# Bidirectional state-space block with adaptive normalization and convolutional gated feed-forward

A Trainium2 kernel in Tile, and a series of changes to it. Each change is traced through the code, then its result is given.

The kernel normalizes 256 prompt and 1024 sample tokens, projects them with split high and low weight parts in `mm3`, and runs a chunked bidirectional state-space scan in chunks of 128 tokens. `ssd_pass1` walks the chunks backward and stores the state that enters each chunk, where there is one, to `s.sbd`; `ssd_pass2` walks forward, reloads those states and accumulates the output in the PSUM tile `yp`. `wout` mixes the scan output with the gated short-convolution output, and `up_group` and `down` run the feed-forward part over two token blocks in six groups. Tiles come from tagged pools whose slots rotate; a slot is reused only after every access of its earlier tile, and semaphores generated from the tracked reads and writes order the engines. Pools `con`, `wst`, `hsp`, `cv`, `xy` and `sd` share SBUF in the first phase, and `sd` closes before the later pools open.

## The inputs

The reference program's inputs, by name, type and shape:

~~~text
x_prompt: float32 [1, 256, 1024]
x_sample: float32 [1, 1024, 1024]
state_ssd_fwd: float32 [1, 1, 8, 64, 128]
state_ssd_bwd: float32 [1, 1, 8, 64, 128]
c: float32 [1, 1024]
c_ctx: float32 [1024]
g_norm1: float32 [1, 1024]
g_norm2: float32 [1, 1024]
w_ada: float32 [1, 1024, 6144]
b_ada: float32 [1, 6144]
w_in: float32 [1, 1024, 3088]
w_conv_short: float32 [1, 3, 512]
w_conv_ssd: float32 [1, 3, 1024]
b_conv_ssd: float32 [1, 1024]
dt_bias: float32 [1, 2, 8]
a_log: float32 [1, 2, 8]
d_skip: float32 [1, 8]
g_ssd_norm: float32 [1, 512]
w_out: float32 [1, 1024, 1024]
w_up: float32 [1, 1024, 5632]
w_ffn_conv: float32 [1, 3, 3, 5632]
b_ffn_conv: float32 [1, 5632]
w_down: float32 [1, 2816, 1024]
g_final: float32 [1024]
~~~

## The kernel

This version passes the check below.

~~~python
import numpy as np
import concourse.bass as bass
import concourse.tile as tile
from concourse import mybir
F32 = mybir.dt.float32
F32R = mybir.dt.float32r
AF = mybir.ActivationFunctionType
ALU = mybir.AluOpType
PSUM = bass.MemoryType.PSUM
DRAM = bass.MemoryType.DRAM
P = 128
D = 1024
KT = D // P
TP, TS = 256, 1024
TT = TP + TS
L = 128
NH = 8
HD = 64
N_IN = 24
N_FF = 22
GW = 64
EPS = 1e-6
TA = TP + 7 * GW
TB = TT - TA
OA = TP + 6 * GW
OB = TT - OA
GROUPS = [4, 4, 4, 4, 3, 3]
_SM = [("g1", 8), ("g2", 8), ("gf", 8), ("wcs", 12), ("wcx", 24), ("bcx", 8), ("dsk", 4),
       ("gsd", 4), ("wff", 44 * 9), ("bff", 44), ("bada", 48), ("cc", 16)]
def _sm_offsets():
    out, o = {}, 0
    for n, w in _SM:
        out[n] = (o, o + w)
        o += w
    return out, o
SMO, SMW = _sm_offsets()
class Norm:
    pass
def body(nc, tc, A):
    cnt = [0]
    def T(pool, shape, tag, bufs, dt=F32):
        cnt[0] += 1
        return pool.tile(list(shape), dt, tag=tag, bufs=bufs, name=f"{tag}_{cnt[0]}")
    def open_pool(name, side="left", **kw):
        g = tc.tile_pool(name=name, bufs=1, side=side, **kw)
        return g, g.__enter__()
    def close_pool(g):
        g.__exit__(None, None, None)
    act = nc.scalar.activation
    V = nc.vector
    dma = nc.sync.dma_start
    def tt(out, a, b, op, eng=None):
        (eng or V).tensor_tensor(out=out, in0=a, in1=b, op=op)
    def stt(out, a, s, b, op0, op1):
        V.scalar_tensor_tensor(out=out, in0=a, scalar=s, in1=b, op0=op0, op1=op1)
    def ts(out, a, s1, s2, op0, op1):
        V.tensor_scalar(out=out, in0=a, scalar1=s1, scalar2=s2, op0=op0, op1=op1)
    g_dr, dr = open_pool("dr", space=DRAM)
    g_con, con = open_pool("con")
    g_wst, wst = open_pool("wst")
    sm = T(con, [P, SMW], "sm", 1)
    dma(sm, A["sm"])
    def smv(n):
        a, b = SMO[n]
        return sm[:, a:b]
    cst = T(con, [P, 128 + 40], "cst", 1)
    dma(cst, A["cst"][:, : 128 + 40])
    ident = cst[:, 0:128]
    sel = cst[:, 128:168]
    rows = T(con, [40, 2], "rows", 1)
    dma(rows, A["rows"])
    ones = T(con, [P, P], "ones", 1)
    V.memset(ones, 1.0)
    epsc = T(con, [P, 1], "epsc", 1)
    V.memset(epsc, EPS)
    arow = T(con, [40, 1], "arow", 1)
    act(arow, rows[:, 0:1], AF.Exp)
    ts(arow, arow, -1.0, None, ALU.mult, ALU.bypass)
    sc = T(con, [P, KT, 32], "sc", 1)
    V.memset(sc, 0.0)
    act(sc[:, :, 0:2], smv("cc").rearrange("p (k v) -> p k v", v=2), AF.Silu)
    mod = T(con, [P, 48, 2], "mod", 1)
    aff = T(con, [P, 2, KT, 2], "aff", 1)
    g_hs, hsp = open_pool("hsp", side="right")
    g_cv, cv = open_pool("cv", side="right")
    g_xy, xy = open_pool("xy", side="right")
    g_sd, sd = open_pool("sd")
    g_ps, ps = open_pool("ps1", space=PSUM)
    mask = T(sd, [P, 2, L], "mask", 1)
    dma(mask, A["cst"][:, 168:168 + 256].rearrange("p (a l) -> p a l", a=2))
    def pacc():
        return T(ps, [P, 1024], "acc", 2)
    def psa():
        return T(ps, [P, 512], "sa", 3)
    def wload(src, lo_eng):
        raw = T(wst, [P, KT, P], "raw", 2)
        dma(raw, src)
        hi = T(wst, [P, KT, P], "whi", 3, F32R)
        act(hi, raw, AF.Copy)
        lo = T(wst, [P, KT, P], "wlo", 3, F32R)
        tt(lo, raw, hi.bitcast(F32), ALU.subtract, lo_eng)
        return hi, lo
    def mm3(outs, wh, wl, n):
        for k in range(n):
            for o, rh, rl in outs:
                nc.tensor.matmul(o, wh[:, k, :], rh(k), start=k == 0, stop=False)
            for o, rh, rl in outs:
                nc.tensor.matmul(o, wh[:, k, :], rl(k), start=False, stop=False)
            for o, rh, rl in outs:
                nc.tensor.matmul(o, wl[:, k, :], rh(k), start=False, stop=k == n - 1)
    def ada(cc):
        pt = [psa(), psa()]
        for k in range(KT):
            w = T(wst, [P, 1024], "raw", 2)
            dma(w, A["w_ada"][k * P:(k + 1) * P, cc * 1024:(cc + 1) * 1024])
            q = 32 * (k % 4)
            for i in range(2):
                nc.tensor.matmul(pt[i][q:q + 32, :], sc[:, k, :], w[:, i * 512:(i + 1) * 512],
                                 start=k < 4, stop=k >= 4, skip_group_check=True,
                                 tile_position=(0, q))
        for i in range(2):
            s = T(cv, [P, 1024], "cv", 4)
            act(s[:, 0:512], pt[i], AF.Copy)
            tp = psa()
            for b in range(4):
                nc.tensor.transpose(tp[:, b * P:(b + 1) * P], s[:, b * P:(b + 1) * P], ident)
            b0 = cc * 8 + i * 4
            V.tensor_reduce(out=mod[:, b0:b0 + 4, :],
                            in_=tp.rearrange("p (b g v) -> p b v g", b=4, g=4)[:, :, 0:2, :],
                            axis=mybir.AxisListType.X, op=ALU.add)
            tt(mod[:, b0:b0 + 4, :], mod[:, b0:b0 + 4, :],
               smv("bada")[:, b0:b0 + 4].unsqueeze(2).broadcast_to([P, 4, 2]), ALU.add)
    def make_aff(i, blk, g):
        stt(aff[:, i], mod[:, blk * 8:(blk + 1) * 8, :], 1.0,
            smv(g).unsqueeze(2).broadcast_to([P, KT, 2]), ALU.add, ALU.mult)
    def col(blk, k, v):
        return mod[:, blk * 8 + k, v:v + 1]
    def rstd(out, acc_ap, n, psf, width):
        pp = psf()
        for a in range(0, n, 512):
            b = min(n, a + 512)
            nc.tensor.matmul(pp[:, a:b], ones, acc_ap[:, a:b], start=True, stop=True)
        act(out, pp[:, 0:n], AF.Ln, scale=1.0 / width, bias=epsc)
        act(out, out, AF.Exp, scale=-0.5)
    xT = A["xT"]
    xp = [T(cv, [P, 4, TP], "xl", 2) for _ in range(2)]
    for q in range(2):
        dma(xp[q], xT[:, 4 * q:4 * q + 4, 0:TP])
    ada(0)
    ada(1)
    accp = T(cv, [P, 4, TP], "cv", 4)
    sqp = T(cv, [P, 4, TP], "cv", 4)
    act(accp, xp[0], AF.Square)
    act(sqp, xp[1], AF.Square)
    tt(accp, accp, sqp, ALU.add)
    tt(accp[:, 0:2], accp[:, 0:2], accp[:, 2:4], ALU.add)
    tt(accp[:, 0], accp[:, 0], accp[:, 1], ALU.add)
    rp = T(cv, [P, TP], "cv", 4)
    rstd(rp, accp[:, 0], TP, psa, D)
    make_aff(0, 1, "g1")
    hp_hi = [T(sd, [P, 4, TP], "bc", 4, F32R) for _ in range(2)]
    hp_lo = [T(sd, [P, 4, TP], "bc", 4, F32R) for _ in range(2)]
    for q in range(2):
        tt(xp[q], xp[q], rp.unsqueeze(1).broadcast_to([P, 4, TP]), ALU.mult)
        for i in range(4):
            k = 4 * q + i
            act(hp_hi[q][:, i], xp[q][:, i], AF.Identity, scale=aff[:, 0, k, 0:1], bias=col(0, k, 0))
            ts(xp[q][:, i], xp[q][:, i], aff[:, 0, k, 0:1], col(0, k, 0), ALU.mult, ALU.add)
        tt(hp_lo[q], xp[q], hp_hi[q].bitcast(F32), ALU.subtract)
    def norm1_sample():
        acc = T(cv, [P, TS], "cv", 4)
        for k in range(KT):
            x = T(cv, [P, TS], "xl", 2)
            dma(x, xT[:, k, TP:TT])
            if k == 0:
                act(acc, x, AF.Square)
            else:
                s = T(cv, [P, TS], "cv", 4)
                act(s, x, AF.Square)
                tt(acc, acc, s, ALU.add)
        r = T(cv, [P, TS], "cv", 4)
        rstd(r, acc, TS, pacc, D)
        his, los = [], []
        for k in range(KT):
            x = T(cv, [P, TS], "xl", 2)
            dma(x, xT[:, k, TP:TT])
            tt(x, x, r, ALU.mult)
            hi = T(hsp, [P, TS], "h", 16, F32R)
            act(hi, x, AF.Identity, scale=aff[:, 0, k, 1:2], bias=col(0, k, 1))
            ts(x, x, aff[:, 0, k, 1:2], col(0, k, 1), ALU.mult, ALU.add)
            lo = T(hsp, [P, TS], "h", 16, F32R)
            tt(lo, x, hi.bitcast(F32), ALU.subtract)
            his.append(hi)
            los.append(lo)
        return his, los
    class S:
        pass
    sets = []
    for name, t0, n, v in (("p", 0, TP, 0), ("s", TP, TS, 1)):
        s = S()
        s.name, s.t0, s.T, s.v, s.nc = name, t0, n, v, n // L
        s.chunks = [(a, min(a + 512, n)) for a in range(0, n, 512)]
        s.csd = T(dr, [2, 2, 4, n], f"csd{name}", 1)
        s.sbd = T(dr, [s.nc, P, 512], f"sbd{name}", 1)
        sets.append(s)
    SP, SS = sets
    oad = T(dr, [4, 2, P, TT], "oad", 1)
    zd = T(dr, [4, P, TT], "zd", 1)
    wdt = T(sd, [P, KT, 32], "wdt", 1)
    V.memset(wdt, 0.0)
    dma(wdt[:, :, 0:16], A["w_dt"])
    def proj(s, m, lo_eng):
        wh, wl = wload(A["w_in"][m], lo_eng)
        pp = pacc()
        outs = []
        for a, b in s.chunks:
            outs.append((pp[:, a:b], (lambda k, a=a, b=b: s.hi(k)[:, a:b]),
                         (lambda k, a=a, b=b: s.lo(k)[:, a:b])))
        mm3(outs, wh, wl, KT)
        return pp[:, 0:s.T]
    def conv1d_sb(out, u, w, n):
        stt(out[:, 1:n], u[:, 0:n - 1], w[0], out[:, 1:n], ALU.mult, ALU.add)
        stt(out[:, 0:n - 1], u[:, 1:n], w[2], out[:, 0:n - 1], ALU.mult, ALU.add)
    def xbc(s, i, out, lo_eng):
        pp = proj(s, 16 + i, lo_eng)
        w = [smv("wcx")[:, i * 3 + t:i * 3 + t + 1] for t in range(3)]
        act(out, pp, AF.Identity, scale=w[1], bias=smv("bcx")[:, i:i + 1])
        conv1d_sb(out, pp, w, s.T)
        act(out, out, AF.Silu)
    def zproj(s, j, lo_eng):
        pp = proj(s, 12 + j, lo_eng)
        z = T(cv, [P, s.T], "xl", 2)
        act(z, pp, AF.Silu)
        dma(zd[j, :, s.t0:s.t0 + s.T], z)
    def outa(s, j, lo_eng):
        n = s.T
        w = [smv("wcs")[:, j * 3 + t:j * 3 + t + 1] for t in range(3)]
        p1 = proj(s, j, lo_eng)
        u = T(cv, [P, n], "cv", 4)
        act(u, p1, AF.Copy)
        p2 = proj(s, 8 + j, lo_eng)
        tt(u, p2, u, ALU.mult)
        v = T(cv, [P, n], "cv", 4)
        act(v, u, AF.Copy, scale=w[1])
        conv1d_sb(v, u, w, n)
        p3 = proj(s, 4 + j, lo_eng)
        tt(v, p3, v, ALU.mult)
        hi = T(cv, [P, n], "xl", 2, F32R)
        act(hi, v, AF.Copy)
        lo = T(cv, [P, n], "xl", 2, F32R)
        tt(lo, v, hi.bitcast(F32), ALU.subtract)
        dma(oad[j, 0, :, s.t0:s.t0 + n], hi.bitcast(F32))
        dma(oad[j, 1, :, s.t0:s.t0 + n], lo.bitcast(F32))
    def dtstage(s):
        n = s.T
        pd = pacc()
        for k in range(KT):
            q = 32 * (k % 4)
            for part, src in enumerate((s.hi, s.lo)):
                for a, b in s.chunks:
                    nc.tensor.matmul(pd[q:q + 32, a:b], wdt[:, k, :], src(k)[:, a:b].bitcast(F32),
                                     start=k < 4 and part == 0, stop=k >= 4 and part == 1,
                                     skip_group_check=True, tile_position=(0, q))
        d4 = T(cv, [P, n], "cv", 4)
        act(d4, pd[:, 0:n], AF.Copy)
        p2 = pacc()
        for a, b in s.chunks:
            nc.tensor.matmul(p2[0:40, a:b], sel, d4[:, a:b], start=True, stop=True)
        v = T(cv, [40, n], "cv", 4)
        act(v, p2[0:40, 0:n], AF.Identity, bias=rows[:, 1:2])
        u = T(cv, [40, n], "cv", 4)
        stt(u, v, -1.0, v, ALU.mult, ALU.min)
        act(u, u, AF.Exp)
        w = T(cv, [40, n], "xl", 2)
        V.tensor_scalar(out=w, in0=u, scalar1=1.0, scalar2=None, op0=ALU.add)
        lw = T(cv, [40, n], "xl", 2)
        act(lw, w, AF.Ln)
        stt(u, w, -1.0, u, ALU.add, ALU.subtract)
        act(w, lw, AF.Exp, scale=-1.0)
        tt(u, u, w, ALU.mult)
        tt(lw, lw, u, ALU.subtract)
        stt(v, v, 0.0, lw, ALU.max, ALU.add)
        da = T(cv, [40, n], "cv", 4)
        V.tensor_scalar(out=da, in0=v, scalar1=arow, scalar2=None, op0=ALU.mult)
        rm = T(cv, [40, n], "cv", 4)
        rm3 = rm.rearrange("p (c l) -> p c l", l=L)
        V.memset(rm, 1.0)
        V.memset(rm3[0:32, :, 0:1], 0.0)
        V.memset(rm3[32:40, :, L - 1:L], 0.0)
        cs = T(cv, [40, n], "xl", 2)
        V.tensor_tensor_scan(out=cs, data0=rm, data1=da, initial=0.0, op0=ALU.mult, op1=ALU.add)
        V.tensor_tensor_scan(out=cs[32:40, ::-1], data0=rm[32:40, ::-1], data1=da[32:40, ::-1],
                             initial=0.0, op0=ALU.mult, op1=ALU.add)
        dma(s.csd[:, 0], cs[0:8, :])
        dma(s.csd[:, 1], cs[32:40, :])
        V.tensor_scalar(out=v, in0=v, scalar1=1e-37, scalar2=None, op0=ALU.max)
        act(v, v, AF.Ln)
        tt(v, v, cs, ALU.subtract)
        ce = T(sd, [40, s.nc], f"ce{s.name}", 1)
        cs3 = cs.rearrange("p (c l) -> p c l", l=L)
        V.tensor_copy(ce[0:32, :], cs3[0:32, :, L - 1])
        V.tensor_copy(ce[32:40, :], cs3[32:40, :, 0])
        e2 = T(cv, [40, n], "xl", 2)
        tt(e2.rearrange("p (c l) -> p c l", l=L), v.rearrange("p (c l) -> p c l", l=L),
           ce.unsqueeze(2).broadcast_to([40, s.nc, L]), ALU.add)
        act(e2, e2, AF.Exp)
        s.tok = T(sd, [P, s.nc, 2, 40], f"tok{s.name}", 1)
        for c0 in range(0, s.nc, 4):
            cn = min(4, s.nc - c0)
            tp = psa()
            for c in range(cn):
                for i, src in enumerate((v, e2)):
                    o = (c * 2 + i) * 40
                    nc.tensor.transpose(tp[:, o:o + 40], src[:, (c0 + c) * L:(c0 + c + 1) * L],
                                        ident[0:40, 0:40])
            act(s.tok[:, c0:c0 + cn].rearrange("p c i r -> p (c i r)"), tp[:, 0:cn * 80], AF.Copy)
        dg = T(cv, [40, 8, 40], "cv", 4)
        for i in range(s.nc):
            V.tensor_scalar(out=dg[:, i, :], in0=ident[0:40, 0:40], scalar1=ce[:, i:i + 1],
                            scalar2=None, op0=ALU.mult)
        pdx = psa()
        nc.tensor.matmul(pdx[:, 0:s.nc * 40], ones[0:40, :],
                         dg[:, 0:s.nc].rearrange("p c r -> p (c r)"), start=True, stop=True)
        s.dec = T(sd, [P, s.nc, 40], f"dec{s.name}", 1)
        act(s.dec.rearrange("p c r -> p (c r)"), pdx[:, 0:s.nc * 40], AF.Exp)
    def tok_major(s, c, want_raw, r0):
        cl = slice(c * L, (c + 1) * L)
        xt = psa()
        for j in range(4):
            nc.tensor.transpose(xt[:, j * P:(j + 1) * P], s.X[j][:, cl], ident)
        bt = psa()
        for g in range(2):
            nc.tensor.transpose(bt[:, g * P:(g + 1) * P], s.B[g][:, cl], ident)
        btok = T(sd, [P, 2, P], "btok", 2)
        act(btok.rearrange("p g n -> p (g n)"), bt[:, 0:256], AF.Copy)
        xd = T(sd, [P, 512], "xd", 3)
        tt(xd.rearrange("p (h q) -> p h q", q=HD), xt.rearrange("p (h q) -> p h q", q=HD),
           s.tok[:, c, 1, r0:r0 + 8].unsqueeze(2).broadcast_to([P, NH, HD]), ALU.mult)
        xtok = None
        if want_raw:
            xtok = T(sd, [P, 512], "xd", 3)
            act(xtok, xt, AF.Copy)
        return btok, xd, xtok
    def state_step(s, c, st, btok, xd, r0, tag):
        ad = psa()
        for g in range(2):
            nc.tensor.matmul(ad[:, g * 256:(g + 1) * 256], btok[:, g, :],
                             xd[:, g * 256:(g + 1) * 256], start=True, stop=True)
        new = T(sd, [P, 512], tag, 3 if tag == "sb" else 2)
        if st is None:
            act(new, ad, AF.Copy)
        else:
            tt(new.rearrange("p (h q) -> p h q", q=HD), st.rearrange("p (h q) -> p h q", q=HD),
               s.dec[:, c, r0:r0 + 8].unsqueeze(2).broadcast_to([P, NH, HD]), ALU.mult)
            tt(new, ad, new, ALU.add)
        return new
    def ssd_pass1(s):
        if s.name == "s":
            st = T(sd, [P, 512], "sb", 3)
            dma(st, A["st"][:, 1])
        else:
            st = None
        for c in range(s.nc - 1, -1, -1):
            if st is not None:
                dma(s.sbd[c], st)
            if c == 0 and s.name == "s":
                break
            btok, xd, _ = tok_major(s, c, False, 32)
            st = state_step(s, c, st, btok, xd, 32, "sb")
        if s.name == "p":
            dma(A["o_stb"], st)
    def ssd_pass2(s):
        if s.name == "s":
            sf = T(sd, [P, 512], "sfw", 2)
            dma(sf, A["st"][:, 0])
        else:
            sf = None
        for c in range(s.nc):
            cl = slice(c * L, (c + 1) * L)
            has_b = not (s.name == "p" and c == s.nc - 1)
            if has_b:
                sb = T(sd, [P, 512], "sb", 3)
                dma(sb, s.sbd[c])
            btok, xd, xtok = tok_major(s, c, True, 0)
            gt = psa()
            for g in range(2):
                nc.tensor.matmul(gt[:, g * P:(g + 1) * P], s.B[g][:, cl], s.C[g][:, cl],
                                 start=True, stop=True)
            yp = T(ps, [P, 4, L], "yp", 1)
            for g in range(2):
                csb = T(sd, [P, 8, L], "csb", 2)
                dma(csb, s.csd[g].rearrange("a h l -> (a h) l")[:, cl].unsqueeze(0)
                    .broadcast_to([P, 8, L]))
                wm = T(sd, [P, 8, L], "wm", 2)
                tt(wm.rearrange("p (a h) l -> p a h l", a=2), csb.rearrange("p (a h) l -> p a h l", a=2),
                   mask.unsqueeze(2).broadcast_to([P, 2, 4, L]), ALU.add)
                for a in range(2):
                    for h in range(4):
                        r = 32 * a + 4 * g + h
                        act(wm[:, a * 4 + h, :], wm[:, a * 4 + h, :], AF.Exp,
                            bias=s.tok[:, c, 0, r:r + 1])
                act(csb, csb, AF.Exp)
                tt(wm[:, 0:4, :], wm[:, 0:4, :], wm[:, 4:8, :], ALU.add)
                tt(wm[:, 0:4, :], gt[:, g * P:(g + 1) * P].unsqueeze(1).broadcast_to([P, 4, L]),
                   wm[:, 0:4, :], ALU.mult)
                tt(csb, csb, s.C[g][:, cl].unsqueeze(1).broadcast_to([P, 8, L]), ALU.mult)
                for hh in range(4):
                    h = 4 * g + hh
                    o = yp[64 * (h % 2):64 * (h % 2) + 64, h // 2, :]
                    mms = [(xtok, wm[:, hh, :])]
                    if sf is not None:
                        mms.append((sf, csb[:, hh, :]))
                    if has_b:
                        mms.append((sb, csb[:, 4 + hh, :]))
                    for i, (lt, rr) in enumerate(mms):
                        nc.tensor.matmul(o, lt[:, h * HD:(h + 1) * HD], rr, start=i == 0,
                                         stop=i == len(mms) - 1, tile_position=(0, 64 * (h % 2)))
            for j in range(4):
                stt(s.X[j][:, cl], s.X[j][:, cl], smv("dsk")[:, j:j + 1], yp[:, j, :],
                    ALU.mult, ALU.add)
            if c < s.nc - 1 or s.name == "p":
                sf = state_step(s, c, sf, btok, xd, 0, "sfw")
        if s.name == "p":
            dma(A["o_stf"], sf)
    PV, PG = nc.vector, nc.gpsimd
    SP.hi = lambda k: hp_hi[k // 4][:, k % 4]
    SP.lo = lambda k: hp_lo[k // 4][:, k % 4]
    SP.X = [T(xy, [P, TP], "xp", 4) for _ in range(4)]
    bcp = [T(sd, [P, TP], "bcp", 4) for _ in range(4)]
    SP.B, SP.C = bcp[0:2], bcp[2:4]
    dtstage(SP)
    for i in range(8):
        xbc(SP, i, (SP.X + bcp)[i], PG)
    hs_hi, hs_lo = norm1_sample()
    for j in range(4):
        zproj(SP, j, PG)
    for j in range(4):
        outa(SP, j, PG)
    SS.hi = lambda k: hs_hi[k]
    SS.lo = lambda k: hs_lo[k]
    dtstage(SS)
    ssd_pass1(SP)
    ssd_pass2(SP)
    SS.X = [T(xy, [P, TS], "xs", 4) for _ in range(4)]
    bcs = [T(sd, [P, TS], "bc", 4) for _ in range(4)]
    SS.B, SS.C = bcs[0:2], bcs[2:4]
    for i in range(8):
        xbc(SS, i, (SS.X + bcs)[i], PV)
    for j in range(4):
        zproj(SS, j, PV)
    ssd_pass1(SS)
    ssd_pass2(SS)
    close_pool(g_sd)
    g_ya, ya = open_pool("ya")
    g_yb, yb = open_pool("yb")
    mya = [[T(ya, [P, TA], "ya", 8, F32R) for _ in range(2)] for _ in range(4)]
    myb = [[T(yb, [P, OB], "yb", 8, F32R) for _ in range(2)] for _ in range(4)]
    for s in sets:
        n = s.T
        acc = T(cv, [P, n], "cv", 4)
        for j in range(4):
            z = T(cv, [P, n], "xl", 2)
            dma(z, zd[j, :, s.t0:s.t0 + n])
            tt(s.X[j], s.X[j], z, ALU.mult)
            if j == 0:
                act(acc, s.X[j], AF.Square)
            else:
                q = T(cv, [P, n], "cv", 4)
                act(q, s.X[j], AF.Square)
                tt(acc, acc, q, ALU.add)
        r = T(cv, [P, n], "cv", 4)
        rstd(r, acc, n, pacc, 512)
        for j in range(4):
            y = s.X[j]
            stt(y, y, smv("gsd")[:, j:j + 1], r, ALU.mult, ALU.mult)
            parts = [(0, n, mya, s.t0)] if s.name == "p" else \
                [(0, TA - TP, mya, TP), (TA - TP, TS, myb, 0)]
            for a, b, dst, o in parts:
                hi = dst[j][0][:, o:o + b - a]
                act(hi, y[:, a:b], AF.Copy)
                tt(dst[j][1][:, o:o + b - a], y[:, a:b], hi.bitcast(F32), ALU.subtract)
    close_pool(g_xy)
    for j in range(4):
        outa(SS, j, PV)
        ada(2 + j)
    make_aff(1, 4, "g2")
    close_pool(g_cv)
    close_pool(g_hs)
    close_pool(g_ps)
    g_ps, ps = open_pool("ps2", space=PSUM)
    g_oa, oa = open_pool("oa")
    g_x1, x1p = open_pool("x1")
    g_nt, nt = open_pool("nt")
    g_ob, ob = open_pool("ob", side="right")
    moa = [[T(oa, [P, TA], "oa", 8, F32R) for _ in range(2)] for _ in range(4)]
    for j in range(4):
        for i in range(2):
            dma(moa[j][i].bitcast(F32), oad[j, i, :, 0:TA])
    x1 = [T(x1p, [P, TT], "x1", 8) for _ in range(KT)]
    for k in range(KT):
        dma(x1[k], xT[:, k, :])
    mob = [[T(ob, [P, TB], "ob", 8, F32R) for _ in range(2)] for _ in range(4)]
    for j in range(4):
        for i in range(2):
            dma(mob[j][i].bitcast(F32), oad[j, i, :, TA:TT])
    def pacc2():
        return T(ps, [P, 1024], "acc", 3)
    mixa = mya + moa
    mixb = myb + mob
    PARTS_A = [(0, 0, TP, 0), (512, TP, TA, 1)]
    PARTS_B = [(256, 0, 256, 1), (512, 256, TB, 1)]
    def wout(src, parts, t0):
        for m in range(KT):
            wh, wl = wload(A["w_out"][m], PV)
            pp = pacc2()
            outs = []
            for c, a, b, v in parts:
                outs.append((pp[:, c:c + b - a],
                             (lambda k, a=a, b=b: src[k][0][:, a:b]),
                             (lambda k, a=a, b=b: src[k][1][:, a:b])))
            mm3(outs, wh, wl, KT)
            for c, a, b, v in parts:
                xx = x1[m][:, t0 + a:t0 + b]
                stt(xx, pp[:, c:c + b - a], col(2, m, v), xx, ALU.mult, ALU.add)
    def norm_stats(t0, n):
        acc = T(nt, [P, TA], "nacc", 1)[:, 0:n]
        for k in range(KT):
            if k == 0:
                act(acc, x1[k][:, t0:t0 + n], AF.Square)
            else:
                q = T(nt, [P, TA], "nq", 2)[:, 0:n]
                act(q, x1[k][:, t0:t0 + n], AF.Square)
                tt(acc, acc, q, ALU.add)
        r = T(nt, [P, TA], "nr", 1)[:, 0:n]
        rstd(r, acc, n, pacc2, D)
        return r
    def norm2(t0, n, parts, alloc, done):
        r = norm_stats(t0, n)
        for k in range(KT):
            t = T(nt, [P, TA], "nq", 2)[:, 0:n]
            tt(t, x1[k][:, t0:t0 + n], r, ALU.mult)
            hi, lo = alloc(k, 0), alloc(k, 1)
            for c, a, b, v in parts:
                act(hi[:, a:b], t[:, a:b], AF.Identity, scale=aff[:, 1, k, v:v + 1], bias=col(3, k, v))
                ts(t[:, a:b], t[:, a:b], aff[:, 1, k, v:v + 1], col(3, k, v), ALU.mult, ALU.add)
            tt(lo, t, hi.bitcast(F32), ALU.subtract)
            done(k, hi, lo)
    wout(mixa, PARTS_A, 0)
    h2 = {}
    def alloc_a(k, i):
        return T(ya, [P, TA], "ya", 8, F32R) if k < 4 else T(oa, [P, TA], "oa", 8, F32R)
    norm2(0, TA, PARTS_A, alloc_a, lambda k, hi, lo: h2.__setitem__(k, (hi, lo)))
    wout(mixb, PARTS_B, TA)
    close_pool(g_ob)
    g_ff, ff = open_pool("ff")
    h2d = T(dr, [KT, 2, P, TB], "h2d", 1)
    ptd = T(dr, [2 * N_FF, P, 2 * GW], "ptd", 1)
    def norm2_b():
        def alloc(k, i):
            return T(nt, [P, TB], "nh", 2, F32R)
        def done(k, hi, lo):
            dma(h2d[k, 0], hi.bitcast(F32))
            dma(h2d[k, 1], lo.bitcast(F32))
        norm2(TA, TB, [(0, 0, TB, 1)], alloc, done)
    def up(blk, m, h2s):
        wh, wl = wload(A["w_up"][m], PG)
        pp = pacc2()
        parts = PARTS_A if blk == 0 else PARTS_B
        outs = []
        for c, a, b, v in parts:
            outs.append((pp[:, c:c + b - a], (lambda k, a=a, b=b: h2s[k][0][:, a:b]),
                         (lambda k, a=a, b=b: h2s[k][1][:, a:b])))
        mm3(outs, wh, wl, KT)
        w = [smv("wff")[:, m * 9 + t:m * 9 + t + 1] for t in range(9)]
        bias = smv("bff")[:, m:m + 1]
        cc = T(ff, [P, 768], "cc", 4)
        def tap(o, u, t):
            stt(o, u, w[t], o, ALU.mult, ALU.add)
        if blk == 0:
            up_, op_ = pp[:, 0:TP], cc[:, 0:TP]
            act(op_, up_, AF.Identity, scale=w[4], bias=bias)
            u = pp[:, 512:960].rearrange("p (r c) -> p r c", c=GW)
            o = cc[:, TP:768].rearrange("p (r c) -> p r c", c=GW)
            act(o[:, 0:7], u, AF.Identity, scale=w[4], bias=bias)
            act(o[:, 7], u[:, 6], AF.Identity, scale=w[1], bias=bias)
            tap(o[:, 1:7], u[:, 0:6], 1)
            tap(o[:, 1:8, 1:], u[:, 0:7, :GW - 1], 0)
            tap(o[:, 1:8, :GW - 1], u[:, 0:7, 1:], 2)
            tap(o[:, 0:7, 1:], u[:, :, :GW - 1], 3)
            tap(o[:, 0:7, :GW - 1], u[:, :, 1:], 5)
            tap(o[:, 0:6, 1:], u[:, 1:7, :GW - 1], 6)
            tap(o[:, 0:6], u[:, 1:7], 7)
            tap(o[:, 0:6, :GW - 1], u[:, 1:7, 1:], 8)
            tap(op_[:, 1:], up_[:, :TP - 1], 3)
            tap(op_[:, :TP - 1], up_[:, 1:], 5)
            dma(ptd[m], cc[:, OA:768])
        else:
            u = pp[:, 256:832].rearrange("p (r c) -> p r c", c=GW)
            o = cc[:, 0:OB].rearrange("p (r c) -> p r c", c=GW)
            dma(cc[:, 0:2 * GW], ptd[m])
            act(o[:, 2:10], u[:, 1:9], AF.Identity, scale=w[4], bias=bias)
            tap(o[:, 1], u[:, 0], 4)
            tap(o[:, 2:10, 1:], u[:, 0:8, :GW - 1], 0)
            tap(o[:, 2:10], u[:, 0:8], 1)
            tap(o[:, 2:10, :GW - 1], u[:, 0:8, 1:], 2)
            tap(o[:, 1:10, 1:], u[:, :, :GW - 1], 3)
            tap(o[:, 1:10, :GW - 1], u[:, :, 1:], 5)
            tap(o[:, 0:9, 1:], u[:, :, :GW - 1], 6)
            tap(o[:, 0:9], u, 7)
            tap(o[:, 0:9, :GW - 1], u[:, :, 1:], 8)
        return cc
    NO = OA
    assert OA == OB == 640
    def up_group(blk, gi, h2s):
        j0 = sum(GROUPS[:gi])
        res = []
        for j in range(j0, j0 + GROUPS[gi]):
            cg = up(blk, j, h2s)
            cu = up(blk, N_FF + j, h2s)
            g = cg[:, 0:NO]
            act(g, g, AF.Silu)
            tt(g, g, cu[:, 0:NO], ALU.mult)
            if gi % 2 == 0:
                hi, lo = [T(yb, [P, NO], "yb", 8, F32R) for _ in range(2)]
            else:
                hi, lo = [T(ff, [P, NO], "g2", 8, F32R) for _ in range(2)]
            act(hi, g, AF.Copy)
            tt(lo, g, hi.bitcast(F32), ALU.subtract)
            res.append((hi, lo))
        return res
    DPARTS = [[(0, TP, 0), (TP, NO, 1)], [(0, 320, 1), (320, NO, 1)]]
    def down(blk, gi, gs):
        nj = GROUPS[gi]
        j0 = sum(GROUPS[:gi])
        t0 = 0 if blk == 0 else OA
        for m in range(KT):
            raw = T(ff, [P, 4, P], "draw", 2)[:, 0:nj]
            off = (j0 * KT + m * nj) * P * P
            dma(raw, A["w_down"][off:off + nj * P * P].rearrange("(p j c) -> p j c", p=P, j=nj))
            wh = T(ff, [P, 4, P], "dhi", 2, F32R)[:, 0:nj]
            act(wh, raw, AF.Copy)
            wl = T(ff, [P, 4, P], "dlo", 2, F32R)[:, 0:nj]
            tt(wl, raw, wh.bitcast(F32), ALU.subtract, PG)
            outs = []
            for a, b, v in DPARTS[blk]:
                pp = T(ps, [P, 512], "dn", 2)
                outs.append((pp[:, 0:b - a], (lambda k, a=a, b=b: gs[k][0][:, a:b]),
                             (lambda k, a=a, b=b: gs[k][1][:, a:b])))
            mm3(outs, wh, wl, nj)
            for (o, _, _), (a, b, v) in zip(outs, DPARTS[blk]):
                xx = x1[m][:, t0 + a:t0 + b]
                stt(xx, o, col(5, m, v), xx, ALU.mult, ALU.add)
    def final(t0):
        r = norm_stats(t0, NO)
        for k in range(KT):
            t = T(nt, [P, TA], "nq", 2)[:, 0:NO]
            stt(t, x1[k][:, t0:t0 + NO], smv("gf")[:, k:k + 1], r, ALU.mult, ALU.mult)
            dma(A["o_y"][k, :, t0:t0 + NO], t)
    for blk in range(2):
        if blk == 0:
            hh = [h2[k] for k in range(KT)]
        else:
            hh = []
            for k in range(KT):
                pr = [T(ya, [P, TA], "ya", 8, F32R) if k < 4 else T(oa, [P, TA], "oa", 8, F32R)
                      for _ in range(2)]
                for i in range(2):
                    dma(pr[i][:, 0:TB].bitcast(F32), h2d[k, i])
                hh.append(pr)
        prev = None
        for gi in range(len(GROUPS)):
            cur = up_group(blk, gi, hh)
            if prev is not None:
                down(blk, gi - 1, prev)
            prev = cur
            if blk == 0 and gi == 1:
                norm2_b()
        down(blk, len(GROUPS) - 1, prev)
        final(0 if blk == 0 else OA)
    for g in (g_ff, g_nt, g_x1, g_oa, g_yb, g_ya, g_wst, g_con, g_ps, g_dr):
        close_pool(g)
_OUT = [("o_y", (KT, P, TT)), ("o_stf", (P, 512)), ("o_stb", (P, 512))]
def _layout(inp):
    a = {k: np.ascontiguousarray(np.asarray(v)) for k, v in inp.items()}
    f = np.float32
    def chan(v):
        return v.reshape(-1, P).T
    x = np.concatenate([a["x_prompt"][0], a["x_sample"][0]], axis=0)
    out = {"xT": x.T.reshape(KT, P, TT).transpose(1, 0, 2)}
    w_in = a["w_in"][0]
    out["w_in"] = w_in[:, :N_IN * P].reshape(KT, P, N_IN, P).transpose(2, 1, 0, 3)
    out["w_dt"] = w_in[:, N_IN * P:].reshape(KT, P, 16).transpose(1, 0, 2)
    out["w_ada"] = a["w_ada"][0]
    out["w_out"] = np.roll(a["w_out"][0].reshape(KT, P, KT, P), -4, axis=0).transpose(2, 1, 0, 3)
    out["w_up"] = a["w_up"][0].reshape(KT, P, 2 * N_FF, P).transpose(2, 1, 0, 3)
    wd = a["w_down"][0].reshape(N_FF, P, KT, P)
    blocks, j0 = [], 0
    for nj in GROUPS:
        blocks.append(wd[j0:j0 + nj].transpose(2, 1, 0, 3).reshape(-1))
        j0 += nj
    out["w_down"] = np.concatenate(blocks)
    sm = {
        "g1": chan(a["g_norm1"][0]), "g2": chan(a["g_norm2"][0]), "gf": chan(a["g_final"]),
        "wcs": a["w_conv_short"][0].reshape(3, 4, P).transpose(2, 1, 0).reshape(P, 12),
        "wcx": a["w_conv_ssd"][0].reshape(3, 8, P).transpose(2, 1, 0).reshape(P, 24),
        "bcx": chan(a["b_conv_ssd"][0]),
        "dsk": chan(np.repeat(a["d_skip"][0], HD)),
        "gsd": chan(a["g_ssd_norm"][0]),
        "wff": a["w_ffn_conv"][0].reshape(9, 2 * N_FF, P).transpose(2, 1, 0).reshape(P, -1),
        "bff": chan(a["b_ffn_conv"][0]), "bada": chan(a["b_ada"][0]),
        "cc": np.stack([chan(a["c_ctx"]), chan(a["c"][0])], axis=2).reshape(P, 16),
    }
    out["sm"] = np.concatenate([sm[n] for n, _ in _SM], axis=1)
    rows = np.zeros((40, 2), f)
    for i, n in enumerate(("a_log", "dt_bias")):
        rows[0:8, i] = a[n][0, 0]
        rows[32:40, i] = a[n][0, 1]
    out["rows"] = rows
    out["st"] = np.stack([a[n][0, 0].transpose(2, 0, 1).reshape(P, 512)
                          for n in ("state_ssd_fwd", "state_ssd_bwd")], axis=1)
    cst = np.zeros((P, 128 + 40 + 256), f)
    cst[:, 0:128] = np.eye(P, dtype=f)
    for r in range(P):
        i = r % 32
        if i < 8:
            cst[r, 128 + i] = 1.0
        elif i < 16:
            cst[r, 128 + 32 + i - 8] = 1.0
    l_, s_ = np.arange(L)[None, :], np.arange(L)[:, None]
    cst[:, 168:296] = np.where(l_ >= s_, 0.0, -1e30)
    cst[:, 296:424] = np.where(l_ <= s_, 0.0, -1e30)
    out["cst"] = cst
    return {k: np.ascontiguousarray(v) for k, v in out.items()}
def kernel(**inputs):
    import concourse.bacc as _bacc
    from concourse.bass_utils import run_bass_kernel_spmd as _run
    nc = _bacc.Bacc("TRN2", target_bir_lowering=False, num_devices=1)
    lay = _layout(inputs)
    arrays, A = {}, {}
    for n, v in lay.items():
        arrays[f"in_{n}"] = v
        A[n] = nc.dram_tensor(f"in_{n}", v.shape, mybir.dt.from_np(v.dtype), kind="ExternalInput").ap()
    for n, shape in _OUT:
        A[n] = nc.dram_tensor(f"out_{n}", shape, F32, kind="ExternalOutput").ap()
    with tile.TileContext(nc) as tc:
        body(nc, tc, A)
    r = _run(nc, [arrays], core_ids=[0]).results[0]
    y = np.ascontiguousarray(r["out_o_y"].reshape(D, TT).T)
    def state(v):
        return np.ascontiguousarray(v.reshape(P, NH, HD).transpose(1, 2, 0))[None, None]
    return (y[None, :TP], y[None, TP:], state(r["out_o_stf"]), state(r["out_o_stb"]))
~~~

## The check

Each version is built for the chip and then run in the instruction-level simulator with its race detector on. The run must end, and the outputs must be finite and agree with the reference within bounds. A version can fail by a data race (a PSUM bank conflict among them), a semaphore race, a deadlock, NaN or inf, wrong values, a read of memory that it has not written, or a refusal by the build. The simulator fills memory that was never written with NaN and refuses most reads of bytes that still belong to an earlier tile. Tile gives a tile its slot at its first write; tiles of one tag take their slots in the order in which the code first writes them, while other ready work may be reordered; a deadlock over slots is found when the kernel is built.

## Change 1, to the kernel above

~~~diff
--- before.py
+++ after.py
@@ -333,12 +333,12 @@
             nc.tensor.transpose(bt[:, g * P:(g + 1) * P], s.B[g][:, cl], ident)
         btok = T(sd, [P, 2, P], "btok", 2)
         act(btok.rearrange("p g n -> p (g n)"), bt[:, 0:256], AF.Copy)
-        xd = T(sd, [P, 512], "xd", 3)
+        xd = T(sd, [P, 512], "xd", 2)
         tt(xd.rearrange("p (h q) -> p h q", q=HD), xt.rearrange("p (h q) -> p h q", q=HD),
            s.tok[:, c, 1, r0:r0 + 8].unsqueeze(2).broadcast_to([P, NH, HD]), ALU.mult)
         xtok = None
         if want_raw:
-            xtok = T(sd, [P, 512], "xd", 3)
+            xtok = T(sd, [P, 512], "xtok", 2)
             act(xtok, xt, AF.Copy)
         return btok, xd, xtok
     def state_step(s, c, st, btok, xd, r0, tag):
~~~

In `tok_major`, `xtok` gets its own tag with two buffers, and `xd` goes from three buffers shared with `xtok` to two of its own. Two things are to be checked: whether each `xd` keeps its slot until the matmuls of `state_step` have read it, and whether pool `sd` with four such slots fits in SBUF beside the other open pools.

Each `xd` is written by the `tt` in `tok_major` and read by the two matmuls of `state_step` in the same chunk; the last sample chunk of `ssd_pass2` skips that call, so its `xd` has no reader. A slot returns only after every access of its tile. The third `xd` therefore waits for matmuls that stand earlier in the code and need no later `xd`. In code order one `xd` is live at a time, so two slots cannot block. Each `xtok` is read by the eight `(xtok, wm[:, hh, :])` matmuls of its own chunk, so its two slots turn over the same way.

Per partition, padded to 32 bytes, `con` takes 5,152 bytes, `wst` 32,768, `hsp` 65,536, `cv` 24,576 and `xy` 20,480: 148,512. `sd` took 62,208; the slots concerned go from 6,144 to 8,192, making 64,256. The sum is 212,768. The Trainium skill, page "SBUF — State Buffer", gives about 208 KiB usable, 224 less 16 of scratch, which is 212,992 bytes, so `sd` fits, though narrowly.

Verdict: it passes the check.

Result: the version passed the check.

## Change 2, to the kernel above

~~~diff
--- before.py
+++ after.py
@@ -691,7 +691,7 @@
     out["w_in"] = w_in[:, :N_IN * P].reshape(KT, P, N_IN, P).transpose(2, 1, 0, 3)
     out["w_dt"] = w_in[:, N_IN * P:].reshape(KT, P, 16).transpose(1, 0, 2)
     out["w_ada"] = a["w_ada"][0]
-    out["w_out"] = np.roll(a["w_out"][0].reshape(KT, P, KT, P), -4, axis=0).transpose(2, 1, 0, 3)
+    out["w_out"] = a["w_out"][0].reshape(KT, P, KT, P).transpose(2, 1, 0, 3)
     out["w_up"] = a["w_up"][0].reshape(KT, P, 2 * N_FF, P).transpose(2, 1, 0, 3)
     wd = a["w_down"][0].reshape(N_FF, P, KT, P)
     blocks, j0 = [], 0
~~~

`_layout` no longer rolls the row blocks of `w_out` by four before it transposes them. Two things are to be checked: whether row block `k` of `w_out` multiplies the channels held in `src[k]` of `wout`, given `mixa = mya + moa` and `mixb = myb + mob`, and whether `A["w_out"][m]` has the shape and axis order that `wload` copies into `raw`.

`mixa = mya + moa` and `mixb = myb + mob` place the state-space tiles at `src[0]` to `src[3]` and the short-convolution tiles, read back from `oad`, at `src[4]` to `src[7]`. `mm3` multiplies `wh[:, k, :]` by `src[k]`. In the kernel above, `np.roll` by -4 put row block `(k + 4) % 8` at position `k`, so state-space tile `j` met rows of block `4 + j` and short-convolution tile `j` met block `j`.

After the diff, position `k` holds block `k`. `mya[0]` is multiplied by rows 0 to 127, which belong to `moa[0]`, and `moa[0]` by rows 512 to 639. All eight products in every output column pair the wrong operands.

The array is still reshaped to `(KT, P, KT, P)` and transposed by `(2, 1, 0, 3)`, so `A["w_out"][m]` is `[P, KT, P]` as `raw` expects, and the build accepts it. `wout` adds the wrong sums to `x1[m]` for both token parts, and `final` writes `o_y` from them. Both token outputs are wrong.

Verdict: it gives wrong values.

Result: the version gave wrong values.

~~~text
output 0 (1, 256, 1024): relative error 1.321e+00 (under 2e-2 is asked for); farthest at (0, 101, 522): 18.624296188354492 for -21.110675811767578
output 1 (1, 1024, 1024): relative error 1.321e+00 (under 2e-2 is asked for); farthest at (0, 1011, 896): 28.590831756591797 for -18.545331954956055
output 2 (1, 1, 8, 64, 128): relative error 9.605e-06 (under 2e-2 is asked for); farthest at (0, 0, 7, 21, 115): 3.2223684787750244 for 3.222402811050415
output 3 (1, 1, 8, 64, 128): relative error 7.734e-06 (under 2e-2 is asked for); farthest at (0, 0, 2, 23, 71): 2.0963470935821533 for 2.096369504928589
~~~

## Change 3, to the kernel above

~~~diff
--- before.py
+++ after.py
@@ -379,7 +379,7 @@
             cl = slice(c * L, (c + 1) * L)
             has_b = not (s.name == "p" and c == s.nc - 1)
             if has_b:
-                sb = T(sd, [P, 512], "sb", 3)
+                sb = T(sd, [P, 512], "sbr", 2)
                 dma(sb, s.sbd[c])
             btok, xd, xtok = tok_major(s, c, True, 0)
             gt = psa()
~~~

The tile that `ssd_pass2` reloads from `s.sbd` moves from tag `"sb"` to a new tag `"sbr"` with two buffers, and tag `"sb"` keeps three. Two things are to be checked: whether each `sb` keeps its slot until the last `yp` matmul of its chunk has read it, and whether pool `sd` with the added slots fits in SBUF beside the other open pools.

Each `sb` is written by `dma(sb, s.sbd[c])` and read by the eight matmuls `(sb, csb[:, 4 + hh, :])` of the same chunk, four heads for each of two `g`. A slot is released only after all its accesses, so the load two chunks later waits for the last of these matmuls, which stand earlier in the code. With two slots the reload place holds, and tag `"sb"` keeps three in every remaining request.

The sizes are per partition, padded to 32 bytes. `con` takes 5,152 bytes, `wst` 32,768, `hsp` 16 × 4,096 = 65,536, `cv` six slots of 4,096 = 24,576, and `xy` 4,096 + 16,384 = 20,480. All five are open while `sd` is open, and they sum to 148,512.

The Trainium skill, page "SBUF — State Buffer", gives about 208 KiB usable, or 212,992 bytes, which leaves at most 64,480. `sd` needed 62,208 before the diff. Tag `"sbr"` adds 2 × 2,048 = 4,096 and releases nothing, so `sd` needs 66,304. That exceeds the room by at least 1,824 bytes, and `sd` cannot be placed.

Verdict: the build refuses it.

Result: the version was refused by the build.

~~~text
ValueError: Not enough space for pool "sd" with 64.75 kb per partition, max_allocated=0 in MemoryType.SB. There was 62.8125 kb per partition left
  Pool allocated at kernel.py:46
  line 746, in kernel: body(nc, tc, A)
  line 681, in body: close_pool(g)
  line 48, in close_pool: g.__exit__(None, None, None)
~~~

## Change 4, on top of change 1

~~~diff
--- before.py
+++ after.py
@@ -346,7 +346,7 @@
         for g in range(2):
             nc.tensor.matmul(ad[:, g * 256:(g + 1) * 256], btok[:, g, :],
                              xd[:, g * 256:(g + 1) * 256], start=True, stop=True)
-        new = T(sd, [P, 512], tag, 3 if tag == "sb" else 2)
+        new = T(sd, [P, 512], tag, 2)
         if st is None:
             act(new, ad, AF.Copy)
         else:
@@ -356,7 +356,7 @@
         return new
     def ssd_pass1(s):
         if s.name == "s":
-            st = T(sd, [P, 512], "sb", 3)
+            st = T(sd, [P, 512], "sbw", 2)
             dma(st, A["st"][:, 1])
         else:
             st = None
@@ -366,7 +366,7 @@
             if c == 0 and s.name == "s":
                 break
             btok, xd, _ = tok_major(s, c, False, 32)
-            st = state_step(s, c, st, btok, xd, 32, "sb")
+            st = state_step(s, c, st, btok, xd, 32, "sbw")
         if s.name == "p":
             dma(A["o_stb"], st)
     def ssd_pass2(s):
@@ -379,7 +379,7 @@
             cl = slice(c * L, (c + 1) * L)
             has_b = not (s.name == "p" and c == s.nc - 1)
             if has_b:
-                sb = T(sd, [P, 512], "sb", 3)
+                sb = T(sd, [P, 512], "sbr", 2)
                 dma(sb, s.sbd[c])
             btok, xd, xtok = tok_major(s, c, True, 0)
             gt = psa()
@@ -634,12 +634,12 @@
         j0 = sum(GROUPS[:gi])
         t0 = 0 if blk == 0 else OA
         for m in range(KT):
-            raw = T(ff, [P, 4, P], "draw", 2)[:, 0:nj]
+            raw = T(wst, [P, 4, P], "draw", 2)[:, 0:nj]
             off = (j0 * KT + m * nj) * P * P
             dma(raw, A["w_down"][off:off + nj * P * P].rearrange("(p j c) -> p j c", p=P, j=nj))
-            wh = T(ff, [P, 4, P], "dhi", 2, F32R)[:, 0:nj]
+            wh = T(wst, [P, 4, P], "dhi", 2, F32R)[:, 0:nj]
             act(wh, raw, AF.Copy)
-            wl = T(ff, [P, 4, P], "dlo", 2, F32R)[:, 0:nj]
+            wl = T(wst, [P, 4, P], "dlo", 2, F32R)[:, 0:nj]
             tt(wl, raw, wh.bitcast(F32), ALU.subtract, PG)
             outs = []
             for a, b, v in DPARTS[blk]:
@@ -691,7 +691,7 @@
     out["w_in"] = w_in[:, :N_IN * P].reshape(KT, P, N_IN, P).transpose(2, 1, 0, 3)
     out["w_dt"] = w_in[:, N_IN * P:].reshape(KT, P, 16).transpose(1, 0, 2)
     out["w_ada"] = a["w_ada"][0]
-    out["w_out"] = np.roll(a["w_out"][0].reshape(KT, P, KT, P), -4, axis=0).transpose(2, 1, 0, 3)
+    out["w_out"] = a["w_out"][0].reshape(KT, P, KT, P).transpose(2, 1, 0, 3)
     out["w_up"] = a["w_up"][0].reshape(KT, P, 2 * N_FF, P).transpose(2, 1, 0, 3)
     wd = a["w_down"][0].reshape(N_FF, P, KT, P)
     blocks, j0 = [], 0
~~~

Tag `"sb"` is split into `"sbw"` and `"sbr"` with two buffers each, the `down` weight tiles move from pool `ff` to `wst`, and `_layout` stops rolling `w_out`. Two things are to be checked: whether `wst` and `sd` at their new sizes fit in SBUF beside the pools open with them, and whether row block `k` of `w_out` matches `src[k]` in `wout`.

The `down` tiles `"draw"`, `"dhi"` and `"dlo"` are 2,048 bytes each with two buffers, so `wst` grows by 12,288 to 45,056 bytes per partition. `wst` opens at the start and stays open throughout, so that space is held while `sd` is open too. `con` takes 5,152, `hsp` 65,536, `cv` 24,576 and `xy` 20,480, for 160,800 together with `wst`.

In the version it starts from, `sd` needs 64,256. Dropping `"sb"` frees 6,144, and `"sbw"` and `"sbr"` take 4,096 each, giving 66,304. The Trainium skill, page "SBUF — State Buffer", gives about 208 KiB usable, 212,992 bytes, so at most 52,192 remain. `sd` is short by at least 14,112 bytes and cannot be placed.

For `w_out`, `src[0]` to `src[3]` hold state-space tiles, which the roll paired with row blocks 4 to 7. Unrolled, position `k` holds block `k`, so every product in `wout` pairs the wrong operands. This second fault shows only in computed values, and the build stops on `sd` before anything is computed.

Verdict: the build refuses it.

Result: the version was refused by the build.

~~~text
ValueError: Not enough space for pool "sd" with 64.75 kb per partition, max_allocated=0 in MemoryType.SB. There was 50.8125 kb per partition left
  Pool allocated at kernel.py:46
  line 746, in kernel: body(nc, tc, A)
  line 681, in body: close_pool(g)
  line 48, in close_pool: g.__exit__(None, None, None)
~~~

## Change 5, on top of change 1

~~~diff
--- before.py
+++ after.py
@@ -314,7 +314,7 @@
                     nc.tensor.transpose(tp[:, o:o + 40], src[:, (c0 + c) * L:(c0 + c + 1) * L],
                                         ident[0:40, 0:40])
             act(s.tok[:, c0:c0 + cn].rearrange("p c i r -> p (c i r)"), tp[:, 0:cn * 80], AF.Copy)
-        dg = T(cv, [40, 8, 40], "cv", 4)
+        dg = T(sd, [40, 8, 40], "dg", 1)
         for i in range(s.nc):
             V.tensor_scalar(out=dg[:, i, :], in0=ident[0:40, 0:40], scalar1=ce[:, i:i + 1],
                             scalar2=None, op0=ALU.mult)
@@ -346,7 +346,7 @@
         for g in range(2):
             nc.tensor.matmul(ad[:, g * 256:(g + 1) * 256], btok[:, g, :],
                              xd[:, g * 256:(g + 1) * 256], start=True, stop=True)
-        new = T(sd, [P, 512], tag, 3 if tag == "sb" else 2)
+        new = T(sd, [P, 512], tag, 2)
         if st is None:
             act(new, ad, AF.Copy)
         else:
@@ -379,7 +379,7 @@
             cl = slice(c * L, (c + 1) * L)
             has_b = not (s.name == "p" and c == s.nc - 1)
             if has_b:
-                sb = T(sd, [P, 512], "sb", 3)
+                sb = T(sd, [P, 512], "sbr", 2)
                 dma(sb, s.sbd[c])
             btok, xd, xtok = tok_major(s, c, True, 0)
             gt = psa()
@@ -634,12 +634,12 @@
         j0 = sum(GROUPS[:gi])
         t0 = 0 if blk == 0 else OA
         for m in range(KT):
-            raw = T(ff, [P, 4, P], "draw", 2)[:, 0:nj]
+            raw = T(wst, [P, 4, P], "draw", 2)[:, 0:nj]
             off = (j0 * KT + m * nj) * P * P
             dma(raw, A["w_down"][off:off + nj * P * P].rearrange("(p j c) -> p j c", p=P, j=nj))
-            wh = T(ff, [P, 4, P], "dhi", 2, F32R)[:, 0:nj]
+            wh = T(wst, [P, 4, P], "dhi", 2, F32R)[:, 0:nj]
             act(wh, raw, AF.Copy)
-            wl = T(ff, [P, 4, P], "dlo", 2, F32R)[:, 0:nj]
+            wl = T(wst, [P, 4, P], "dlo", 2, F32R)[:, 0:nj]
             tt(wl, raw, wh.bitcast(F32), ALU.subtract, PG)
             outs = []
             for a, b, v in DPARTS[blk]:
@@ -691,7 +691,7 @@
     out["w_in"] = w_in[:, :N_IN * P].reshape(KT, P, N_IN, P).transpose(2, 1, 0, 3)
     out["w_dt"] = w_in[:, N_IN * P:].reshape(KT, P, 16).transpose(1, 0, 2)
     out["w_ada"] = a["w_ada"][0]
-    out["w_out"] = np.roll(a["w_out"][0].reshape(KT, P, KT, P), -4, axis=0).transpose(2, 1, 0, 3)
+    out["w_out"] = a["w_out"][0].reshape(KT, P, KT, P).transpose(2, 1, 0, 3)
     out["w_up"] = a["w_up"][0].reshape(KT, P, 2 * N_FF, P).transpose(2, 1, 0, 3)
     wd = a["w_down"][0].reshape(N_FF, P, KT, P)
     blocks, j0 = [], 0
~~~

`dg` moves to pool `sd`, `state_step` asks for two buffers, the `ssd_pass2` reload takes tag `"sbr"`, the `down` weight tiles move to `wst`, and `_layout` stops rolling `w_out`. Two things are to be checked: whether row block `k` of `w_out` matches `src[k]` in `wout`, and whether `wst` and `sd` at their new sizes fit in SBUF beside the pools open with them.

`mixa = mya + moa` puts state-space tiles at `src[0]` to `src[3]`, which the roll paired with row blocks 4 to 7. Unrolled, position `k` holds block `k`, a mismatch that shows only in computed values. On size, `wst` grows by 12,288 to 45,056 bytes, leaving at most 52,192 of 208 KiB beside `con`, `hsp`, `cv` and `xy`. With `"dg"` at one slot and `"sbr"` and `"sb"` at two each, `sd` needs 67,584 and does not fit. The size of `wst` is complete only once `down` has asked for `"draw"`.

A third place is reached earlier. `ssd_pass1(SP)` starts with `st = None`, and its two `state_step` calls reach `new = T(sd, [P, 512], tag, 2)` with tag `"sb"`, which sets two slots. `ssd_pass2(SP)` takes its state tiles under `"sbr"` and `"sfw"` and does not ask for `"sb"`.

`ssd_pass1(SS)` then takes the `s.name == "s"` branch, where the unchanged `st = T(sd, [P, 512], "sb", 3)` asks for three. One tag in one pool has one slot count, so the request conflicts, and the build stops there before `down` is reached.

Verdict: the build refuses it.

Result: the version was refused by the build.

~~~text
AssertionError: In a pool, same tags must have the same bufs, align_bytes and offset, but bufs 3 != 2 or align_bytes 32 != 32 or offset None != None for sb
  line 746, in kernel: body(nc, tc, A)
  line 451, in body: ssd_pass1(SS)
  line 359, in ssd_pass1: st = T(sd, [P, 512], "sb", 3)
  line 43, in T: return pool.tile(list(shape), dt, tag=tag, bufs=bufs, name=f"{tag}_{cnt[0]}")
~~~
